# A change to a kernel

A Trainium2 kernel in raw Bass. Each change is traced through the code before it is run; then its result is given, and at the end why.

## The inputs

From the reference program:

~~~python
D_MODEL = 1024
BATCH = 1
SEQ = 1024
DEPTH = 1
HEAD_DIM = 64
N_SB_HEADS = 8
N_FOX_HEADS = 8
D_SB = N_SB_HEADS * HEAD_DIM
D_FOX = N_FOX_HEADS * HEAD_DIM
D_MIX = D_SB + D_FOX
D_IN = 3 * D_SB + 3 * D_FOX + D_MIX + N_FOX_HEADS
Q_BLOCK = 128
EPS = 1e-6
kernel_name = "hybrid_stickbreaking_fox_adaln"
_drawn_inputs = setup_inputs
def setup_inputs(seed: int = 0) -> dict:
    key = jax.random.key(seed)
    ks = jax.random.split(key, 12)
    x = jax.random.normal(ks[0], (BATCH, SEQ, D_MODEL), jnp.float32)
    c = jax.random.normal(ks[1], (BATCH, D_MODEL), jnp.float32)
    w_ada = jax.random.normal(ks[2], (DEPTH, D_MODEL, 3 * D_MODEL), jnp.float32) * (0.1 * D_MODEL ** -0.5)
    b_ada = jax.random.normal(ks[3], (DEPTH, 3 * D_MODEL), jnp.float32) * 0.02
    g_norm = 1.0 + 0.02 * jax.random.normal(ks[4], (DEPTH, D_MODEL), jnp.float32)
    w_in = jax.random.normal(ks[5], (DEPTH, D_MODEL, D_IN), jnp.float32) * (D_MODEL ** -0.5)
    b_f = (jnp.linspace(1.0, 6.0, N_FOX_HEADS, dtype=jnp.float32)[None, :]
           + 0.1 * jax.random.normal(ks[6], (DEPTH, N_FOX_HEADS), jnp.float32))
    g_grp = 1.0 + 0.02 * jax.random.normal(ks[7], (DEPTH, D_MIX), jnp.float32)
    w_out = jax.random.normal(ks[8], (DEPTH, D_MIX, D_MODEL), jnp.float32) * (D_MIX ** -0.5)
    g_final = 1.0 + 0.02 * jax.random.normal(ks[9], (D_MODEL,), jnp.float32)
    return {"x": x, "c": c, "w_ada": w_ada, "b_ada": b_ada, "g_norm": g_norm,
            "w_in": w_in, "b_f": b_f, "g_grp": g_grp, "w_out": w_out, "g_final": g_final}
def setup_inputs(seed=0):
    import zlib
    import numpy as np
    out = dict(_drawn_inputs(seed))
    spreads = {}
    factors = {'g_norm': 3.303, 'g_grp': 5.587, 'g_final': 2.848}
    for name, (base, spread) in spreads.items():
        noise = np.random.default_rng([zlib.crc32(name.encode()), seed]).standard_normal(out[name].shape)
        drawn = base * np.exp(spread * noise) if base else spread * noise
        out[name] = __import__('jax').numpy.asarray(drawn.astype(out[name].dtype))
    for name, factor in factors.items():
        out[name] = (out[name] * factor).astype(out[name].dtype)
    return out
~~~

## The kernel

This version passes the check below. Parts that the changes do not touch are left out, as marked.

~~~python
from contextlib import ExitStack
import numpy as np
import concourse.bass as bass
from concourse import mybir
def hybrid_trunk_kernel(nc, x, x_t, c, w_ada_t, const_cols, w_blocks, w_f, w_out, g_final, identity, out):
    fp32 = mybir.dt.float32
    fp32r = mybir.dt.float32r
    bf16 = mybir.dt.bfloat16
    ALU = mybir.AluOpType
    ACT = mybir.ActivationFunctionType
    P = 128
    SEQ, D = x.shape
    HD = 64
    DC = D // P
    TB = SEQ // P
    HALF = 512
    NHALF = SEQ // HALF
# ... lines 18 to 24 left out
    SCALE = HD ** -0.5
# ... lines 26 to 38 left out
    blocks = [(0, "q"), (0, "k"), (0, "v"), (-1, "f")]
    for p in range(PAIRS):
        if p + 1 < PAIRS:
            blocks += [(p + 1, "q"), (p + 1, "k"), (p, "g"), (p + 1, "v")]
        else:
# ... lines 44 to 50 stand in the diff
    k_units = [i for i, u in enumerate(units) if u[1] == "k"]
    def w_block(p, kind):
        t, j = p % 2, p // 2
        group = 6 + t if kind == "g" else 3 * t + "qkv".index(kind)
        return w_blocks[group * (N_TYPE // P) + j]
    first_pieces = [(0, 0), (0, 1), (0, 2)]
    for d in range(3, DC):
        first_pieces += [(1, d - 3), (0, d)]
    first_pieces += [(1, d) for d in range(DC - 3, DC)]
# ... lines 60 to 86 left out
    LO_UNITS = numbered([u for u in units if u[1] != "v"])
    LAST = PAIRS - 1
    Y_SPLIT = numbered([LAST - 1, LAST])
    jobs = [("w", h, m) for h in range(NHALF) for m in range(DC)]
    jobs += [("y", h, m) for m in range(LAST - 2) for h in range(NHALF)]
# ... lines 92 to 111 left out
    with ctx:
        def sb(name, shape, dt=fp32):
            return ctx.enter_context(nc.sbuf_tensor(name, shape, dt))
# ... lines 115 to 118 left out
        w_split_dram = nc.dram_tensor("w_split_scratch", (NHALF, 2, P, DC, HALF), fp32, kind="Internal").ap()
# ... lines 120 to 122 left out
        h_hi = sb("h_hi", [P, DC, SEQ], fp32r)
        w_raw = sb("w_raw", [P, DC, P])
        w_f_raw = sb("w_f_raw", [P, DC, 8])
        w_hi = sb("w_hi", [P, 2, DC, P], fp32r)
        w_lo = sb("w_lo", [P, 2, DC, P], fp32r)
        def sb_with_early(name, shape, early_shapes):
            base = (nc.sbuf_base + 31) // 32 * 32
            whole = sb(name, shape, fp32r)
# ... lines 131 to 140 left out
        h_lo, (_, x_rows) = sb_with_early("h_lo", [P, DC, SEQ], [[P, DC // 2, SEQ], [P, DC // 2, SEQ]])
# ... lines 142 to 145 left out
        work = sb("work", [P, 9, SEQ])
        U = [work[:, 0, :], work[:, 1, :]]
        R = [work[:, 2, :], work[:, 3, :]]
# ... lines 149 to 152 left out
        sq_sum = sb("sq_sum", [P, 2, SEQ])
        spare = sb("spare", [P, 2, HALF])
        gate_half = spare[:, 0, :]
        o_shift = spare[:, 1, :].rearrange("p (s n) -> p s n", s=2)
        ident = sb("ident", [P, P])
        ident_bf = sb("ident_bf", [P, P], bf16)
        mask_f = sb("mask_f", [P, 2, P])
# ... lines 160 to 166 stand in the diff
        g_grp_sb = small[:, 56:64]
# ... lines 168 to 173 stand in the diff
        rms_t = small[:, 128:144]
        ss_o = small[:, 144:160]
        b_f_sb = small[0:8, 64:65]
        row_max = small[:, 164:168]
        neg_max = small[:, 168:170]
        row_sum = small[:, 170:172]
        row_inv = small[:, 172:174]
        bf_neg = small[0:8, 174:175]
        ss_last = small[:, 175:176]
        psum = ctx.enter_context(nc.psum_tensor("psum", [P, 8, 512], fp32))
        PROJ = [psum[:, i, :] for i in range(8)]
        SCORE = [psum[:, 2, :], psum[:, 3, :], psum[:, 4, :]]
        TRANS = [psum[:, 5, :], psum[:, 6, :]]
        OUT = psum[:, 7, :]
# ... lines 188 to 202 left out
        s_ada = sem("s_ada")
        s_b1 = sem("s_b1")
        s_acol = sem("s_acol")
# ... lines 206 to 208 left out
        s_hhi = sem("s_hhi")
# ... lines 210 to 213 left out
        s_wraw = sem("s_wraw")
        s_wearly = [sem(f"s_wearly{i}") for i in range(3)]
        s_fzero = sem("s_fzero")
        s_whi = sem("s_whi")
        s_wlo = sem("s_wlo")
        s_proj = sem("s_proj")
# ... lines 220 to 270 left out
        s_fin = sem("s_fin")
        s_fsq = sem("s_fsq")
        s_done = sem("s_done")
        s_xr = [sem(f"s_xr{i}") for i in range(TB)]
# ... lines 275 to 281 stand in the diff
            return x_late[:, d, :] if th else work[:, d // 2, (d % 2) * HALF:(d % 2 + 1) * HALF]
        def x_room(th, d):
            return x_late[:, d:d + 2, :] if th else work[:, d // 2, :].rearrange("p (a n) -> p a n", a=2)
        def raw_of(b):
            return (w_raw[:], w_early[:, 0], w_early[:, 1], w_f_raw[:])[b] if b < N_FIRST else w_raw[:]
        def w_parts(b):
            if b in (2, 3):
                flat = stacks[:, 1, :, :, :].rearrange("p h s (c n) -> p (h s) c n", n=P)
                return flat[:, 2 * (b - 2)], flat[:, 2 * (b - 2) + 1]
            return w_hi[:, b % 2], w_lo[:, b % 2]
# ... lines 292 to 304 left out
        w_flat = w_raw[:].rearrange("p c n -> p (c n)")
# ... lines 306 to 326 left out
        def _(sp):
            sp.dma_start(CUM[0], c[0:1, :].partition_broadcast(P)).then_inc(s_c, 16)
            def load_w(b):
                sp.wait_ge(s_wlo, 1 if b == N_FIRST else b)
                sp.dma_start(w_raw[:], w_block(*blocks[b])).then_inc(s_wraw, 16)
            def load_ada(n):
                if n == 6:
                    sp.wait_ge(s_cact, 1)
                before = ada_slot_before(n)
                if before is not None:
                    sp.wait_ge(s_ada, before + 1)
# ... lines 338 to 340 left out
            def load_x(th, j):
                sp.dma_start(x_room(th, 2 * j),
                             x_t[th, 2 * j:2 * j + 2].rearrange("c p n -> p c n")).then_inc(s_x[4 * th + j], 16)
            for j in range(4):
# ... lines 345 to 350 stand in the diff
                sp.dma_start(x_rows[:, t, :], x_tiles[4 + t]).then_inc(s_xrow[t], 16)
            for n in range(2, 6):
                load_ada(n)
            for j in range(4):
# ... lines 355 to 357 left out
            load_w(N_FIRST)
            for n in range(2 * DC, 2 * DC + LATE_SLOTS):
                load_ada(n)
            def store_gate():
                sp.wait_ge(s_gate, 1)
                sp.dma_start(gate_dram.rearrange("a (b p) -> p (a b)", p=P), a_cols,
                             allow_slow_non_contiguous=True).then_inc(s_gst, 16)
            def load_job(n):
                kind, half, m = jobs[n]
                cols = slice(half * HALF, (half + 1) * HALF)
                slot = n % 2
                if (n - 1) // DC != n // DC and kind == "w":
# ... lines 370 to 372 left out
                    sp.dma_start(gate_half, gate_dram[0:1, cols].partition_broadcast(P)).then_inc(s_grow, 16)
# ... lines 374 to 381 left out
                sp.dma_start(R[slot][:, 0:HALF], src[:, cols]).then_inc(s_jld[slot], 16)
# ... lines 383 to 479 left out
        def _(pool):
            nc.gpsimd.memset(mask_f[:], 0.0).then_inc(s_mask, 1)
            nc.gpsimd.memset(w_parts(N_FIRST - 1)[0].bitcast(fp32), 0.0).then_inc(s_fzero, 1)
            pool.wait_ge(s_mask, 1)
            nc.gpsimd.affine_select(out=mask_f[:, 0, :], in_=mask_f[:, 0, :], compare_op=ALU.is_gt, fill=MASKED,
                                    base=0, pattern=[[-1, P]], channel_multiplier=1).then_inc(s_mask, 1)
# ... lines 486 to 504 stand in the diff
                piece, hi = R[slot][:, 0:HALF], R[slot][:, HALF:2 * HALF]
                pool.wait_ge(s_jld[slot], 16 * (n // 2 + 1))
                if kind == "w":
                    pool.wait_ge(s_grow, 16 * (half + 1))
                    nc.gpsimd.tensor_tensor(piece, piece, gate_half, ALU.mult).then_inc(s_jsc, 1)
                    pool.wait_ge(s_jsc, n + 1)
                nc.gpsimd.tensor_scalar(hi.bitcast(fp32r), piece, 1.0, 1.0, ALU.mult, ALU.mult).then_inc(s_jhi, 1)
                pool.wait_ge(s_jhi, n + 1)
                nc.gpsimd.tensor_tensor(piece.bitcast(fp32r), piece, hi, ALU.subtract).then_inc(s_jlo, 1)
            def split_quarter(k):
                width = SEQ // QUARTERS
                piece, hi = gate_half[:, 0:width], gate_half[:, width:2 * width]
                pool.wait_ge(s_qld, 16 * (k + 1))
                nc.gpsimd.tensor_scalar(hi.bitcast(fp32r), piece, 1.0, 1.0, ALU.mult, ALU.mult).then_inc(s_qhi, 1)
                pool.wait_ge(s_qhi, k + 1)
                nc.gpsimd.tensor_tensor(piece.bitcast(fp32r), piece, hi, ALU.subtract).then_inc(s_qlo, 1)
            def load_y_parts(m):
# ... lines 522 to 529 left out
                elif m < 4:
                    hi, lo = y_parts(m)
                    pool.dma_start(lo, y_split_dram[m, :, 0, :]).then_inc(s_ypl[m], 16)
                    pool.dma_start(hi, y_split_dram[m, :, 1, :]).then_inc(s_ypl[m], 16)
                else:
                    pool.dma_start(stacks[:, 1, 0, 0:2, :], y_split_dram[m]).then_inc(s_ypl[m], 16)
            def load_wo(kind, half):
                rows = slice(kind * DC // 2, (kind + 1) * DC // 2)
# ... lines 538 to 545 stand in the diff
                nc.gpsimd.tensor_tensor(U[g % 2][:, 0:n - 1], U[g % 2][:, 0:n - 1], R[g % 2][:, 1:n],
                                        ALU.mult).then_inc(s_prob, 1)
            def fx_probs(g):
                n = (g % TB + 1) * P
                pool.wait_ge(s_inv, FX_UNIT[g])
                nc.gpsimd.tensor_scalar(U[g % 2][:, 0:n], U[g % 2][:, 0:n], row_inv[:, g % 2:g % 2 + 1], 1.0,
                                        ALU.mult, ALU.mult).then_inc(s_prob, 1)
            def gate_pair(p):
                pool.wait_ge(s_pvd, (p + 1) * STEPS // 2)
                pool.wait_ge(s_plo, LO_UNITS[p, "g", 1])
                nc.gpsimd.tensor_tensor(G_T, G_T, O_T, ALU.mult).then_inc(s_y, 1)
            def add_squares(p):
                pool.wait_ge(s_sqa, p + 1)
                nc.gpsimd.tensor_tensor(sq_sum[:, p % 2, :], sq_sum[:, p % 2, :], VT, ALU.add).then_inc(s_sq, 1)
            split_w(N_FIRST)
            sb_probs(0)
            sb_probs(1)
            for g in range(UNITS):
# ... lines 564 to 572 left out
                b = N_FIRST + 4 * p + i // 4 + 1
                if i % 4 == 0 and b < len(blocks):
                    split_w(b)
                before = (p, i - 1)
                if before in JOB_AT:
                    do_job(JOB_AT[before])
                if before in QUARTER_AT:
                    split_quarter(QUARTER_AT[before])
# ... lines 581 to 586 left out
                if p == LAST:
# ... lines 588 to 593 left out
                    if i == 6:
                        pool.wait_ge(s_proj, len(units))
# ... lines 596 to 603 left out
                        pool.wait_ge(s_score, S_PIECE[LAST * STEPS + TB - 1, 1])
                        load_y_parts(5)
            pool.wait_ge(s_pvd, GROUPS)
            pool.wait_ge(s_t, T_ITEM["T", UNITS - 1, 1])
            nc.gpsimd.tensor_tensor(SQUARES, O_T, O_T, ALU.mult).then_inc(s_sq, 1)
# ... lines 609 to 615 stand in the diff
            nc.scalar.activation(CUM[1], CUM[0], ACT.Sigmoid).then_inc(s_csig, 1)
            act.wait_ge(s_ones, 1)
            nc.scalar.activation(root_first, ones, ACT.Sqrt)
            def x_squares():
                for d in range(DC):
                    if d % 2 == 0:
                        act.wait_ge(s_x[d // 2], 16)
                    if d >= 2:
                        act.wait_ge(s_xadd, max(1, d - 2))
                    nc.scalar.activation(x_sq[:, d % 2, :], x_tile(0, d), ACT.Square).then_inc(s_xsq, 1)
            def row_squares(t):
                act.wait_ge(s_xrow[t], 16)
                nc.scalar.activation(x_rows[:, t, :], x_rows[:, t, :], ACT.Square,
                                     accum_out=ss_x[:, 4 + t:5 + t]).then_inc(s_ssx, 1)
            def x_roots(h):
                act.wait_ge(s_rv, h + 1)
                nc.scalar.activation(rms_s[:, 4 * h:4 * h + 4], rms_v[:, 4 * h:4 * h + 4], ACT.Sqrt).then_inc(s_rs, 1)
            def roots_down(h):
                act.wait_ge(s_rdown, h + 1)
                nc.scalar.activation(roots[:, h, :], psum[:, ROOT_BANK[h], :], ACT.Copy).then_inc(s_rall, 1)
            def split_first_w(b):
                hi = w_parts(b)[0]
                if b == 0:
                    act.wait_ge(s_wraw, 16)
                else:
                    act.wait_ge(s_wearly[b - 1], 16)
                if blocks[b][1] == "f":
# ... lines 643 to 653 stand in the diff
                st = p % 2
                cols = slice(th * HALF, (th + 1) * HALF)
                if first:
                    act.wait_ge(s_proj, u + 1)
                if kind == "k":
                    for a in range(2):
                        src = bank[a * HD:(a + 1) * HD, :]
                        if a == 0 and first or a == 1 and second:
                            nc.scalar.activation(stacks[0:HD, st, a, 1, cols], src, ACT.Copy)
                            nc.scalar.activation(stacks[HD:P, st, a, 1, cols], src,
# ... lines 664 to 667 left out
                if kind == "q":
                    nc.scalar.activation(stacks[0:HD, st, 0, 0, cols], bank[0:HD, :], ACT.Copy, scale=SCALE)
                    nc.scalar.activation(stacks[0:HD, st, 1, 0, cols], bank[HD:P, :], ACT.Copy,
                                         scale=SCALE).then_inc(s_phi, 1)
                elif kind == "v":
                    if p >= 4:
                        act.wait_ge(s_sq, squares_added(p - 2))
                    nc.scalar.activation(VT[:, cols], bank, ACT.Copy).then_inc(s_phi, 1)
                elif kind == "g":
                    if p == LAST:
                        act.wait_ge(s_wlo, len(blocks))
# ... lines 679 to 682 left out
                    nc.scalar.activation(gate_of(p)[:, cols], bank, ACT.Sigmoid).then_inc(s_phi, 1)
                else:
                    nc.scalar.activation(CUM[1][0:8, cols], bank[F_LO:F_LO + 8, :], ACT.Copy).then_inc(s_phi, 1)
            def scores_out(g):
                for j, (a, e) in enumerate(pieces(g)):
                    if is_sb(g):
# ... lines 689 to 696 left out
                        nc.scalar.activation(R[g % 2][:, a:e], bank, ACT.Sigmoid, scale=-1.0).then_inc(s_sig, 1)
                if not is_sb(g):
                    n = (g % TB + 1) * P
                    act.wait_ge(s_max, FX_UNIT[g])
                    nc.scalar.activation(U[g % 2][:, 0:n], U[g % 2][:, 0:n], ACT.Exp, bias=neg_max[:, g % 2:g % 2 + 1],
# ... lines 702 to 712 left out
            def vt_out(p, j):
                n = T_ITEM["V", p, j]
                act.wait_ge(s_t, n)
                if (p, j) == (1, 0):
                    act.wait_ge(s_ada, 3 * DC)
                bank = TRANS[(n - 1) % 2].rearrange("p (b d) -> p b d", d=P)
                for a in range(2):
                    last = nc.scalar.activation(v_stack[:, p % 2, a, 4 * j:4 * j + 4, 0:HD],
                                                bank[:, :, a * HD:(a + 1) * HD], ACT.Copy)
                last.then_inc(s_thi, 1)
# ... lines 723 to 734 left out
            def last_squares():
                assert D == 2 ** (2 * (D.bit_length() // 2))
                t = TB - 1
                for half, done, sums in ((0, s_finh, ss_x[:, t:t + 1]), (1, s_fin, ss_last)):
                    act.wait_ge(done, 1 if half == 0 else TB)
                    place = (t % 2) * D + half * HALF
                    nc.scalar.activation(pt_hi[:].rearrange("p a n -> p (a n)")[:, place:place + HALF],
                                         RES[t][:, half * HALF:(half + 1) * HALF], ACT.Square, scale=D ** -0.5,
# ... lines 743 to 746 left out
            def final_square(t):
                act.wait_ge(s_fin, t + 1)
                nc.scalar.activation(pt_hi[:].rearrange("p a n -> p (a n)")[:, (t % 2) * D:(t % 2 + 1) * D], RES[t],
                                     ACT.Square, accum_out=ss_x[:, t:t + 1]).then_inc(s_fsq, 1)
# ... lines 751 to 774 stand in the diff
                act.wait_ge(s_plo, LO_UNITS[-1, "f", 1])
                nc.scalar.activation(CUM[1][0:8, :], G_T[0:8, :], ACT.Abs, bias=b_f_sb).then_inc(s_fa, 1)
                act.wait_ge(s_fa, 1)
                nc.scalar.activation(CUM[1][0:8, :], CUM[1][0:8, :], ACT.Exp, scale=-1.0).then_inc(s_fa, 1)
                act.wait_ge(s_fa, 2)
# ... lines 780 to 786 stand in the diff
                p, i = g // STEPS, g % STEPS
                u = 2 * N_FIRST + 8 * p + i // 2
                if p == LAST and i == SUMS_AT + 1:
                    act.wait_ge(s_rv, 3)
# ... lines 791 to 805 left out
                if i % 2 == 1 and u < len(units):
                    proj_out(u, second=False)
                if i % 2 == 0 and 2 * N_FIRST < u < len(units) + 1:
# ... lines 809 to 825 left out
        def _(dve):
            refined = [0]
            def inverse_root(y, v, s, t, number):
# ... lines 829 to 832 left out
                nc.vector.tensor_tensor(t, y, y, ALU.mult).then_inc(s_rn, 1)
                dve.wait_ge(s_rn, steps + 2)
                nc.vector.tensor_tensor(t, t, v, ALU.mult).then_inc(s_rn, 1)
                dve.wait_ge(s_rn, steps + 3)
                nc.vector.tensor_scalar(t, t, -0.5, 1.5, ALU.mult, ALU.add).then_inc(s_rn, 1)
                dve.wait_ge(s_rn, steps + 4)
                nc.vector.tensor_tensor(y, y, t, ALU.mult).then_inc(s_rn, 1)
                dve.wait_ge(s_rn, steps + 5)
                refined[0] += 5
            def mean_square(v, ss, n):
                nc.vector.tensor_scalar(v, ss, 1.0 / n, EPS, ALU.mult, ALU.add).then_inc(s_rv, 1)
            def x_roots(h):
                if h == 0:
                    dve.wait_ge(s_xsum, 1)
                    mean_square(rms_v[:, 0:4], psum[:, SUM_BANK, 0:4], D)
                else:
                    dve.wait_ge(s_ssx, 4)
                    mean_square(rms_v[:, 4:8], ss_x[:, 4:8], D)
                dve.wait_ge(s_rv, h + 1)
                inverse_root(rms_y[:, 4 * h:4 * h + 4], rms_v[:, 4 * h:4 * h + 4], rms_s[:, 4 * h:4 * h + 4],
                             rms_t[:, 4 * h:4 * h + 4], h + 1)
                for t in range(4):
                    last = nc.vector.tensor_scalar(root_diag[:, 1 - h, t * P:(t + 1) * P], ident[:],
                                                   rms_y[:, 4 * h + t:4 * h + t + 1], None, ALU.mult)
                last.then_inc(s_diag, 1)
# ... lines 858 to 864 left out
            nc.vector.tensor_tensor(CUM[0], CUM[0], CUM[1], ALU.mult).then_inc(s_cact, 1)
            dve.wait_ge(s_cact, 1)
            def ada_column(n):
                stage = ada_stage(n)
                dve.wait_ge(s_wa[ada_slot(n)], 16 * ada_loads(n))
                col = ada_column_of(n)
# ... lines 871 to 886 stand in the diff
                dve.wait_ge(s_x[4 * th + d // 2], 16)
                dve.wait_ge(s_acol, d + 1)
                if n >= 2:
                    dve.wait_ge(s_hlo, n - 1)
                nc.vector.scalar_tensor_tensor(out=spare[:, n % 2, :], in0=x_tile(th, d), scalar=a_cols[:, d:d + 1],
                                               in1=roots[:, th, :], op0=ALU.mult, op1=ALU.mult).then_inc(s_xscaled, 1)
            def h_lo_piece(n):
# ... lines 894 to 900 stand in the diff
                p, kind, th = units[u]
                bank = PROJ[proj_bank(u)]
                st = p % 2
                cols = slice(th * HALF, (th + 1) * HALF)
                if kind == "v":
                    return
                if kind == "k":
                    for a in range(2):
                        if a == 0 and first or a == 1 and second:
# ... lines 910 to 913 left out
                            for half in range(2):
                                last = nc.vector.tensor_tensor(
                                    stacks[half * HD:(half + 1) * HD, st, a, 2, cols], bank[a * HD:(a + 1) * HD, :],
                                    stacks[0:HD, st, a, 1, cols].bitcast(fp32), ALU.subtract)
                            if a == 1:
                                last.then_inc(s_plo, 1)
# ... lines 920 to 923 left out
                if kind == "q":
                    for a in range(2):
                        last = nc.vector.scalar_tensor_tensor(
                            out=stacks[HD:P, st, a, 0, cols], in0=bank[a * HD:(a + 1) * HD, :], scalar=SCALE,
                            in1=stacks[0:HD, st, a, 0, cols].bitcast(fp32), op0=ALU.mult, op1=ALU.subtract)
                    last.then_inc(s_plo, 1)
                elif kind == "g":
                    gate = gate_of(p)[:, cols]
                    nc.vector.scalar_tensor_tensor(out=gate, in0=bank, scalar=g_grp_sb[:, p_col(p):p_col(p) + 1],
                                                   in1=gate, op0=ALU.mult, op1=ALU.mult).then_inc(s_plo, 1)
                else:
                    nc.vector.tensor_tensor(G_T[0:8, cols], bank[0:8, :], CUM[1][0:8, cols],
                                            ALU.add).then_inc(s_plo, 1)
            def p_col(p):
                return (p % 2) * (PAIRS // 2) + p // 2
            def scores_out(g):
                n = (g % TB + 1) * P
                if is_sb(g):
                    dve.wait_ge(s_sig, SB_PIECE[g, len(pieces(g)) - 1])
                    nc.vector.tensor_tensor_scan(R[g % 2][:, 0:n][:, ::-1], R[g % 2][:, 0:n][:, ::-1],
                                                 R[g % 2][:, 0:n][:, ::-1], 1.0, ALU.mult,
# ... lines 945 to 953 left out
                for j, (a, e) in enumerate(pieces(g)):
                    dve.wait_ge(s_score, S_PIECE[g, j])
                    nc.vector.tensor_tensor_reduce(
                        out=U[slot][:, a:e], in0=SCORE[(S_PIECE[g, j] - 1) % 3][:, 0:e - a],
                        in1=CUM[unit(g)[1]][:, a:e], scale=1.0, scalar=LOWEST, op0=ALU.add, op1=ALU.max,
# ... lines 959 to 965 left out
            def values_out(q):
# ... lines 967 to 972 left out
                nc.vector.tensor_tensor(O_T[a * HD:(a + 1) * HD, qb * P:(qb + 2) * P], OUT[0:HD, 0:2 * P],
                                        o_shift[a * HD:(a + 1) * HD, q % 2, :], ALU.add).then_inc(s_pvd, 1)
            def vt_out(p, j):
# ... lines 976 to 978 left out
                for a in range(2):
                    last = nc.vector.tensor_tensor(v_stack[:, p % 2, a, 4 * j:4 * j + 4, HD:P],
                                                   bank[:, :, a * HD:(a + 1) * HD],
                                                   v_stack[:, p % 2, a, 4 * j:4 * j + 4, 0:HD].bitcast(fp32),
                                                   ALU.subtract)
                last.then_inc(s_tfree, 1)
            def squares_out(p):
# ... lines 986 to 989 left out
                cols = slice((p % 2) * TB, (p % 2 + 1) * TB)
                nc.vector.tensor_tensor(ss_o[:, cols], TRANS[(n - 1) % 2][:, 0:TB], ss_o[:, cols],
                                        ALU.add).then_inc(s_tfree, 1)
            def pt_out(g):
                for j, (a, e) in enumerate(tgroups(g)):
# ... lines 995 to 998 left out
                    nc.vector.tensor_tensor(pt_lo[:, a:e, q0:q0 + P], bank, pt_hi[:, a:e, q0:q0 + P].bitcast(fp32),
                                            ALU.subtract).then_inc(s_tfree, 1)
            def sb_part_out(n):
# ... lines 1002 to 1006 left out
                nc.vector.scalar_tensor_tensor(out=half, in0=PROJ[n % 2], scalar=rms_y[:, t:t + 1], in1=half,
                                               op0=ALU.mult, op1=ALU.add).then_inc(s_osb, 1)
            def forget_sums():
                nc.vector.tensor_scalar(bf_neg, b_f_sb, -1.0, None, ALU.mult).then_inc(s_f, 1)
                dve.wait_ge(s_f, 1)
                dve.wait_ge(s_fa, 1)
                nc.vector.tensor_scalar(G_T[0:8, :], G_T[0:8, :], -1.0, bf_neg, ALU.mult, ALU.add).then_inc(s_f, 1)
# ... lines 1014 to 1017 left out
                nc.vector.tensor_tensor_scan(CUM[0][0:8, :], G_T[0:8, :], CUM[1][0:8, :], 0.0, ALU.add,
                                             ALU.add).then_inc(s_f, 1)
            def split_y(m, source):
                hi, lo = y_parts(m)
                n = Y_SPLIT[m]
                nc.vector.tensor_copy(hi, source).then_inc(s_yhi, 1)
                dve.wait_ge(s_yhi, n)
                nc.vector.tensor_tensor(lo, source, hi.bitcast(fp32), ALU.subtract).then_inc(s_ylo, 1)
# ... lines 1026 to 1032 stand in the diff
                    dve.wait_ge(s_xadd, d - 1)
                nc.vector.tensor_tensor(root_diag[:, 0, :], x_sq[:, 0, :] if d == 1 else root_diag[:, 0, :],
# ... lines 1035 to 1055 stand in the diff
                p, i = g // STEPS, g % STEPS
                if g + 1 < UNITS and not is_sb(g + 1):
                    inverse_sum(g + 1)
                u = 2 * N_FIRST + 8 * p + i // 2
                if p == LAST and i > SB_FROM:
# ... lines 1061 to 1070 left out
                if p == 0 and i == GATE_FROM + DC:
                    dve.wait_ge(s_ada, 3 * DC)
                    nc.vector.scalar_tensor_tensor(out=a_cols[:], in0=ada[:, 2 * DC:3 * DC], scalar=1.0,
                                                   in1=b_ada_sb[:, 2 * DC:3 * DC], op0=ALU.add,
                                                   op1=ALU.add).then_inc(s_gate, 1)
# ... lines 1076 to 1090 left out
                if i % 2 == 1 and u < len(units):
                    proj_out(u, second=False)
                if i % 2 == 0 and 2 * N_FIRST < u < len(units) + 1:
# ... lines 1094 to 1097 left out
            nc.vector.tensor_tensor(GATE_LAST, GATE_LAST, O_T, ALU.mult).then_inc(s_y, 1)
# ... lines 1099 to 1105 left out
            def add_parts(t):
# ... lines 1107 to 1113 left out
                if t == TB - 1:
                    for half, in_psum, done in ((0, s_oph, s_finh), (1, s_op, s_fin)):
                        dve.wait_ge(in_psum, 1 if half == 0 else TB)
                        nc.vector.scalar_tensor_tensor(out=tile[:, half, :], in0=psum[:, 2 * (t % 4) + half, :],
                                                       scalar=rms_y[:, TB + t:TB + t + 1], in1=tile[:, half, :],
                                                       op0=ALU.mult, op1=ALU.add).then_inc(done, 1)
                    return
                nc.vector.scalar_tensor_tensor(out=tile, in0=psum[:, 2 * (t % 4):2 * (t % 4) + 2, :],
                                               scalar=rms_y[:, TB + t:TB + t + 1], in1=tile, op0=ALU.mult,
                                               op1=ALU.add).then_inc(s_fin, 1)
            def mean_of_tile(t):
                if t == TB - 1:
                    dve.wait_ge(s_fsq, TB + 1)
                    nc.vector.scalar_tensor_tensor(out=row_max[:, t % 2:t % 2 + 1], in0=ss_x[:, t:t + 1], scalar=EPS,
                                                   in1=ss_last, op0=ALU.add, op1=ALU.add).then_inc(s_rv, 1)
# ... lines 1129 to 1131 left out
            def final_norm(t):
# ... lines 1133 to 1135 left out
                for cols in [slice(0, D)] if t < TB - 1 else [slice(0, HALF), slice(HALF, D)]:
                    nc.vector.scalar_tensor_tensor(out=RES[t][:, cols], in0=RES[t][:, cols],
                                                   scalar=row_inv[:, slot:slot + 1], in1=CUM[1][:, cols],
                                                   op0=ALU.mult, op1=ALU.mult).then_inc(s_done, 1)
# ... lines 1140 to 1148 left out
        def _(pe):
            pe.wait_ge(s_id, 16)
            def sum_x_squares():
                pe.wait_ge(s_xadd, DC - 1)
                for t in range(4):
                    last = nc.tensor.matmul(psum[:, SUM_BANK, t:t + 1], root_diag[:, 0, t * P:(t + 1) * P], ones,
                                            start=True, stop=True)
                last.then_inc(s_xsum, 1)
            def spread_roots(th):
                pe.wait_ge(s_diag, th + 1)
                nc.tensor.matmul(psum[:, ROOT_BANK[th], :], ones_square[:], root_diag[:, 1 - th, :], start=True,
                                 stop=True).then_inc(s_rdown, 1)
            def first_piece(n):
                th, d = first_pieces[n]
                cols = slice(th * HALF, (th + 1) * HALF)
# ... lines 1164 to 1173 stand in the diff
                    nc.tensor.matmul(bank, hi, h_hi[:, d, cols], start=(d == 0), stop=False)
                    if blocks[b][1] != "f":
                        nc.tensor.matmul(bank, lo, h_hi[:, d, cols], start=False, stop=False)
                    if d == DC - 1:
                        pe.wait_ge(s_hlo, n + 1)
                        nc.tensor.matmul(bank, hi, h_lo[:, d, cols], start=False, stop=True).then_inc(s_proj, 1)
# ... lines 1180 to 1187 stand in the diff
                b = block_no[p, kind]
                bank = PROJ[proj_bank(u)]
                cols = slice(th * HALF, (th + 1) * HALF)
                if first == 0:
                    pe.wait_ge(s_wlo, b + 1)
                    earlier = [v for v in range(u) if proj_bank(v) == proj_bank(u)]
                    if earlier:
                        before = units[earlier[-1]]
                        if before[1] == "v":
                            pe.wait_ge(s_phi, earlier[-1] + 1)
                        else:
                            pe.wait_ge(s_plo, LO_UNITS[before])
                for c_ in range(first, last_chunk):
                    hi, lo = (w[:, c_, :] for w in w_parts(b))
                    nc.tensor.matmul(bank, hi, h_hi[:, c_, cols], start=(c_ == 0), stop=False)
                    nc.tensor.matmul(bank, hi, h_lo[:, c_, cols], start=False, stop=False)
                    last = nc.tensor.matmul(bank, lo, h_hi[:, c_, cols], start=False, stop=(c_ == DC - 1))
                if last_chunk == DC:
                    last.then_inc(s_proj, 1)
            def scores(g):
# ... lines 1208 to 1211 left out
                if g == 2:
                    pe.wait_ge(s_phi, unit_no[0, "v", 0] + 1)
                if g == 4 or g % STEPS == 0 and g > 0:
                    pe.wait_ge(s_plo, LO_UNITS[p, "k", 1])
                for j, (c0, c1) in enumerate(pieces(g)):
                    n = S_PIECE[g, j]
                    bank = SCORE[(n - 1) % 3]
                    if n > 3:
                        before = piece_list[n - 4]
                        if is_sb(before[0]):
                            pe.wait_ge(s_sig, SB_PIECE[before])
                        else:
                            pe.wait_ge(s_logit, FX_PIECE[before])
                    diagonal = c1 == (qb + 1) * P
                    nc.tensor.matmul(bank[:, 0:c1 - c0], q, stacks[:, p % 2, a, 1, c0:c1], start=True, stop=False)
                    last = nc.tensor.matmul(bank[:, 0:c1 - c0], q, stacks[:, p % 2, a, 2, c0:c1], start=False,
                                            stop=not diagonal)
                    if diagonal:
                        last = nc.tensor.matmul(bank[:, c1 - c0 - P:c1 - c0], ident_bf[:],
                                                mask_bf[:, 0 if is_sb(g) else 1, :], start=False, stop=True)
                    last.then_inc(s_score, 1)
# ... lines 1233 to 1237 left out
            def transpose_v(p, j):
                pe.wait_ge(s_phi, unit_no[p, "v", j] + 1)
# ... lines 1240 to 1242 left out
                for k in range(4):
                    last = nc.tensor.transpose(bank[:, k * P:(k + 1) * P],
                                               VT[:, (4 * j + k) * P:(4 * j + k + 1) * P], ident[:])
                last.then_inc(s_t, 1)
            def transpose_probs(g):
# ... lines 1248 to 1250 left out
                for j, (a, e) in enumerate(tgroups(g)):
                    bank = next_bank(("T", g, j))
                    for k in range(a, e):
                        last = nc.tensor.transpose(bank[:, (k - a) * P:(k - a + 1) * P],
                                                   U[g % 2][:, k * P:(k + 1) * P], ident[:])
                    last.then_inc(s_t, 1)
            def sum_squares(p):
# ... lines 1258 to 1260 left out
                for t in range(TB):
                    last = nc.tensor.matmul(bank[:, t:t + 1], squares[:, t * P:(t + 1) * P], ones, start=True, stop=True)
                last.then_inc(s_t, 1)
            def values(q):
# ... lines 1265 to 1267 left out
                if q == 0:
                    pe.wait_ge(s_phi, unit_no[0, "v", 1] + 1)
                if q >= 1:
                    pe.wait_ge(s_pvd, q)
                for k in range(qb + 2):
                    c0 = 0 if k <= qb else P
                    for n, src in enumerate((pt_hi, pt_lo)):
                        last = nc.tensor.matmul(OUT[:, c0:2 * P], v_stack[:, p % 2, a, k, :], src[:, k, c0:2 * P],
                                                start=(k == 0 and n == 0), stop=(k == qb + 1 and n == 1))
                last.then_inc(s_pv, 1)
            def out_products(bank, kind, t, half, pairs):
                for j in pairs:
                    m = kind * (PAIRS // 2) + j
                    hi, lo = y_parts(2 * j + kind)
                    yh, yl = hi[:, t * P:(t + 1) * P], lo[:, t * P:(t + 1) * P]
                    cols = slice(half * HALF, (half + 1) * HALF)
                    for k, (y_, w_) in enumerate(((yh, h_hi), (yh, h_lo), (yl, h_hi))):
                        last = nc.tensor.matmul(psum[:, bank, :], y_, w_[:, m, cols], start=(j == 0 and k == 0),
                                                stop=(j == PAIRS // 2 - 1 and k == 2))
                return last
# ... lines 1288 to 1301 left out
            def fx_part(t, pairs):
# ... lines 1303 to 1314 left out
                for half in range(2):
                    last = out_products(2 * (t % 4) + half, 1, t, half, pairs)
                    if t == TB - 1 and half == 0:
                        last.then_inc(s_oph, 1)
                if pairs[-1] == PAIRS // 2 - 1:
                    last.then_inc(s_op, 1)
            pe.wait_ge(s_ones, 1)
# ... lines 1322 to 1328 stand in the diff
            scores(0)
            scores(1)
            transpose_v(0, 0)
            for g in range(UNITS):
                p, i = g // STEPS, g % STEPS
                u = 2 * N_FIRST + 8 * p + i // 2
                if 0 < g and u < len(units) and (p + 1 < PAIRS or i < 4):
# ... lines 1336 to 1363 left out
def kernel(x, c, w_ada, b_ada, g_norm, w_in, b_f, g_grp, w_out, g_final):
    import concourse.bacc as bacc
    from concourse.bass_utils import run_bass_kernel_spmd
    def columns(v):
        return np.ascontiguousarray(np.asarray(v).reshape(-1, 128).T)
# ... lines 1369 to 1378 left out
    consts = np.ascontiguousarray(np.concatenate([columns(b_ada), columns(g_norm), columns(g_grp), b_f_rows], 1))
# ... lines 1380 to 1398 left out
~~~

## The check

Each version is built for the chip and then run in the instruction-level simulator with its race detector on. The run must end, and the outputs must be finite and agree with the reference within bounds. A version can fail by a data race, a semaphore race, a deadlock, NaN or inf, wrong values, a read of memory that it has not written, or a refusal by the build. The simulator fills memory that was never written with NaN and refuses most reads of bytes that still belong to an earlier tile. The race detector takes semaphore waits and drains, with what follows from them, as order. Queue order serves between TensorE's matmuls and transposes, except in the row-tile case below; on another engine it does not order a compute instruction's write after an earlier compute instruction's read, whatever the distance. It also counts as data races, when nothing orders them, two engines on one PSUM bank and 32-partition quadrant, reads included; two matmuls from different row tiles of one tiling mode into one bank and quadrant; and two Pool instructions in which different Q7 cores both read or both write the same 16 partitions, the cores being counted from each operand's start partition. A wait on an engine's compute instruction covers its earlier compute instructions. Most reads of SBUF or PSUM bytes last written under another tensor's name are refused, padding included.

## Change 1, to the kernel above

~~~diff
--- before.py
+++ after.py
@@ -44,7 +44,8 @@
             blocks += [(p, "g")]
     N_FIRST = 4
     F_LO = 32
-    units = [(p, kind, h) for h in range(NHALF) for p, kind in blocks[:N_FIRST]]
+    units = [(p, kind, 0) for p, kind in blocks[:N_FIRST]]
+    units += [(p, kind, 1) for p, kind in (blocks[0], blocks[3], blocks[1], blocks[2])]
     units += [(p, kind, h) for p, kind in blocks[N_FIRST:] for h in range(NHALF)]
     block_no = {b: i for i, b in enumerate(blocks)}
     unit_no = {u: i for i, u in enumerate(units)}
@@ -160,7 +161,7 @@
         mask_bf = sb("mask_bf", [P, 2, P], bf16)
         ones_square = sb("ones", [P, P])
         ones = ones_square[:, 0:1]
-        small = sb("small", [P, 192])
+        small = sb("small", [P, 200])
         ada = small[:, 0:24]
         b_ada_sb = small[:, 24:48]
         g_norm_sb = small[:, 48:56]
@@ -168,6 +169,7 @@
         a_cols = small[:, 176:184]
         root_first = small[:, 184:185]
         ss_x = small[:, 72:80]
+        shift = small[:, 192:200]
         rms_v = small[:, 80:96]
         rms_s = small[:, 96:112]
         rms_y = small[:, 112:128]
@@ -275,7 +277,7 @@
         s_store = [sem(f"s_store{i}") for i in range(TB)]
         block = ctx.enter_context(nc.Block())
         def proj_bank(u):
-            return (2, 3, 4, 5, 0, 1, 7, 6)[u] if u < 2 * N_FIRST else u % 2
+            return (2, 3, 4, 5, 0, 6, 1, 7)[u] if u < 2 * N_FIRST else u % 2
         SUM_BANK = 0
         ROOT_BANK = (1, 6)
         def x_tile(th, d):
@@ -345,6 +347,7 @@
                 load_x(0, j)
             for n in range(2):
                 load_ada(n)
+            sp.dma_start(w_raw[:], w_block(0, "q")).then_inc(s_wraw, 16)
             sp.dma_start(w_early[:, 0], w_block(0, "k")).then_inc(s_wearly[0], 16)
             sp.dma_start(w_early[:, 1], w_block(0, "v")).then_inc(s_wearly[1], 16)
             for t in range(4):
@@ -486,19 +489,13 @@
             nc.gpsimd.affine_select(out=mask_f[:, 1, :], in_=mask_f[:, 1, :], compare_op=ALU.is_ge, fill=MASKED,
                                     base=0, pattern=[[-1, P]], channel_multiplier=1).then_inc(s_mask, 1)
             def split_w(b):
-                if b >= N_FIRST:
-                    before = b - N_FIRST if b < N_FIRST + 2 else b - 2
-                    pool.wait_ge(s_proj, unit_no[blocks[before] + (1,)] + 1)
+                before = b - N_FIRST if b < N_FIRST + 2 else b - 2
+                pool.wait_ge(s_proj, unit_no[blocks[before] + (1,)] + 1)
                 hi, lo = w_parts(b)
-                if b >= N_FIRST:
-                    pool.wait_ge(s_wraw, 16 * (b - N_FIRST + 2))
-                    nc.gpsimd.tensor_scalar(hi, w_raw[:], 1.0, 1.0, ALU.mult, ALU.mult).then_inc(s_whi, 1)
+                pool.wait_ge(s_wraw, 16 * (b - N_FIRST + 2))
+                nc.gpsimd.tensor_scalar(hi, w_raw[:], 1.0, 1.0, ALU.mult, ALU.mult).then_inc(s_whi, 1)
                 pool.wait_ge(s_whi, b + 1)
-                if blocks[b][1] == "f":
-                    nc.gpsimd.tensor_tensor(hi[:, :, F_LO:F_LO + 8], raw_of(b), hi[:, :, 0:8].bitcast(fp32),
-                                            ALU.subtract).then_inc(s_wlo, 1)
-                    return
-                nc.gpsimd.tensor_tensor(lo, raw_of(b), hi.bitcast(fp32), ALU.subtract).then_inc(s_wlo, 1)
+                nc.gpsimd.tensor_tensor(lo, w_raw[:], hi.bitcast(fp32), ALU.subtract).then_inc(s_wlo, 1)
             def do_job(n):
                 kind, half, m = jobs[n]
                 slot = n % 2
@@ -538,8 +535,6 @@
                 cols = slice(half * HALF, (half + 1) * HALF)
                 pool.dma_start(h_lo[:, rows, cols], w_split_dram[half, 0, :, rows, :]).then_inc(s_wol[2 * kind + half], 16)
                 pool.dma_start(h_hi[:, rows, cols], w_split_dram[half, 1, :, rows, :]).then_inc(s_wol[2 * kind + half], 16)
-            for b in range(N_FIRST):
-                split_w(b)
             def sb_probs(g):
                 n = (g % TB + 1) * P
                 pool.wait_ge(s_scan, SB_UNIT[g])
@@ -609,7 +604,6 @@
         @block.scalar
         def _(act):
             act.dma_start(ident[:], identity).then_inc(s_id, 16)
-            act.dma_start(w_raw[:], w_block(0, "q")).then_inc(s_wraw, 16)
             act.dma_start(small[:, 24:65], const_cols).then_inc(s_const, 16)
             act.dma_start(w_f_raw[:], w_f).then_inc(s_wearly[2], 16)
             act.wait_ge(s_c, 16)
@@ -643,11 +637,19 @@
                     act.wait_ge(s_fzero, 1)
                     hi = hi[:, :, 0:8]
                 nc.scalar.activation(hi, raw_of(b), ACT.Copy).then_inc(s_whi, 1)
+            def norm_columns(d):
+                act.wait_ge(s_b1, 1)
+                act.wait_ge(s_ada, 2 * d + 2)
+                nc.scalar.activation(shift[:, d:d + 1], ada[:, d:d + 1], ACT.Identity, bias=b_ada_sb[:, d:d + 1])
+                nc.scalar.activation(a_cols[:, d:d + 1], ada[:, DC + d:DC + d + 1], ACT.Identity,
+                                     bias=b_ada_sb[:, DC + d:DC + d + 1],
+                                     scale=g_norm_sb[:, d:d + 1]).then_inc(s_acol, 1)
             def h_piece(n):
                 th, d = first_pieces[n]
                 act.wait_ge(s_xscaled, n + 1)
+                act.wait_ge(s_acol, d + 1)
                 nc.scalar.activation(h_hi[:, d, th * HALF:(th + 1) * HALF], spare[:, n % 2, :], ACT.Identity,
-                                     bias=ada[:, d:d + 1]).then_inc(s_hhi, 1)
+                                     bias=shift[:, d:d + 1]).then_inc(s_hhi, 1)
             def proj_out(u, first=True, second=True):
                 p, kind, th = units[u]
                 bank = PROJ[proj_bank(u)]
@@ -751,24 +753,28 @@
                 act.wait_ge(s_rv, 5 + t)
                 nc.scalar.activation(row_sum[:, t % 2:t % 2 + 1], row_max[:, t % 2:t % 2 + 1],
                                      ACT.Sqrt).then_inc(s_rs, 1)
+            x_squares()
+            norm_columns(0)
+            x_roots(0)
             split_first_w(0)
-            x_squares()
             split_first_w(1)
-            x_roots(0)
+            roots_down(0)
             split_first_w(2)
-            row_squares(0)
-            row_squares(1)
-            roots_down(0)
             split_first_w(3)
+            norm_columns(1)
             for n in range(2 * DC):
-                if n == 1:
-                    row_squares(2)
-                    row_squares(3)
-                if n == 2:
-                    x_roots(1)
                 if first_pieces[n] == (1, 0):
                     roots_down(1)
                 h_piece(n)
+                if n == 0:
+                    row_squares(0)
+                    row_squares(1)
+                    row_squares(2)
+                    row_squares(3)
+                if n == 1:
+                    x_roots(1)
+                if n + 2 < 2 * DC and first_pieces[n + 2][0] == 0:
+                    norm_columns(first_pieces[n + 2][1])
             for u in range(N_FIRST):
                 proj_out(u)
             def forget_sums():
@@ -780,7 +786,7 @@
                 nc.scalar.activation(CUM[1][0:8, :], CUM[1][0:8, :], ACT.Ln, bias=1.0).then_inc(s_fa, 1)
             scores_out(0)
             scores_out(1)
-            for u in (4, 7, 5, 6):
+            for u in range(N_FIRST, 2 * N_FIRST):
                 proj_out(u)
             vt_out(0, 0)
             for g in range(UNITS):
@@ -871,16 +877,17 @@
                 nc.vector.tensor_tensor_reduce(out=stage, in0=stage, in1=CUM[0], scale=1.0, scalar=0.0,
                                                op0=ALU.mult, op1=ALU.add,
                                                accum_out=ada[:, col:col + 1]).then_inc(s_ada, 1)
-            def norm_columns(d):
-                dve.wait_ge(s_ada, 2 * d + 2)
-                nc.vector.tensor_tensor(ada[:, d:d + 1], ada[:, d:d + 1], b_ada_sb[:, d:d + 1], ALU.add)
-                nc.vector.scalar_tensor_tensor(out=a_cols[:, d:d + 1], in0=ada[:, DC + d:DC + d + 1],
-                                               scalar=b_ada_sb[:, DC + d:DC + d + 1], in1=g_norm_sb[:, d:d + 1],
-                                               op0=ALU.add, op1=ALU.mult).then_inc(s_acol, 1)
             dve.wait_ge(s_const, 16)
-            nc.vector.tensor_scalar(b_ada_sb[:, DC:2 * DC], b_ada_sb[:, DC:2 * DC], 1.0, None,
-                                    ALU.add).then_inc(s_b1, 1)
-            dve.wait_ge(s_b1, 1)
+            nc.vector.scalar_tensor_tensor(out=b_ada_sb[:, DC:2 * DC], in0=b_ada_sb[:, DC:2 * DC], scalar=1.0,
+                                           in1=g_norm_sb, op0=ALU.add, op1=ALU.mult).then_inc(s_b1, 1)
+            def split_first_w(b):
+                hi, lo = w_parts(b)
+                dve.wait_ge(s_whi, b + 1)
+                if blocks[b][1] == "f":
+                    nc.vector.tensor_tensor(hi[:, :, F_LO:F_LO + 8], raw_of(b), hi[:, :, 0:8].bitcast(fp32),
+                                            ALU.subtract).then_inc(s_wlo, 1)
+                    return
+                nc.vector.tensor_tensor(lo, raw_of(b), hi.bitcast(fp32), ALU.subtract).then_inc(s_wlo, 1)
             def scale_x(n):
                 th, d = first_pieces[n]
                 dve.wait_ge(s_rall, th + 1)
@@ -894,7 +901,7 @@
                 th, d = first_pieces[n]
                 dve.wait_ge(s_hhi, n + 1)
                 cols = slice(th * HALF, (th + 1) * HALF)
-                nc.vector.scalar_tensor_tensor(out=h_lo[:, d, cols], in0=spare[:, n % 2, :], scalar=ada[:, d:d + 1],
+                nc.vector.scalar_tensor_tensor(out=h_lo[:, d, cols], in0=spare[:, n % 2, :], scalar=shift[:, d:d + 1],
                                                in1=h_hi[:, d, cols].bitcast(fp32), op0=ALU.add,
                                                op1=ALU.subtract).then_inc(s_hlo, 1)
             def proj_out(u, first=True, second=True):
@@ -1026,7 +1033,6 @@
             def columns(d):
                 ada_column(2 * d)
                 ada_column(2 * d + 1)
-                norm_columns(d)
             for d in range(1, DC):
                 dve.wait_ge(s_xsq, d + 1)
                 if d >= 2:
@@ -1035,21 +1041,29 @@
                                         x_sq[:, d % 2, :], ALU.add).then_inc(s_xadd, 1)
             columns(0)
             x_roots(0)
+            split_first_w(0)
+            split_first_w(1)
+            scale_x(0)
             columns(1)
-            scale_x(0)
-            for n in range(2 * DC):
+            scale_x(1)
+            h_lo_piece(0)
+            split_first_w(2)
+            split_first_w(3)
+            columns(2)
+            scale_x(2)
+            h_lo_piece(1)
+            x_roots(1)
+            for n in range(2, 2 * DC):
                 if n + 1 < 2 * DC:
                     scale_x(n + 1)
                 h_lo_piece(n)
-                if n == 0:
-                    x_roots(1)
                 if n + 2 < 2 * DC and first_pieces[n + 2][0] == 0:
                     columns(first_pieces[n + 2][1])
             for u in (0, 1, 3):
                 proj_out(u)
             scores_out(0)
             scores_out(1)
-            for u in (4, 7, 5):
+            for u in range(N_FIRST, 2 * N_FIRST):
                 proj_out(u)
             vt_out(0, 0)
             for g in range(UNITS):
@@ -1164,10 +1178,9 @@
                 pe.wait_ge(s_hhi, n + 1)
                 if (th, d) == (1, 0):
                     pe.wait_ge(s_rall, 2)
-                last = None
-                for b in range(N_FIRST):
-                    u = N_FIRST * th + b
-                    bank = PROJ[proj_bank(u)]
+                order = [block_no[units[u][0:2]] for u in range(N_FIRST * th, N_FIRST * (th + 1))]
+                for b in order:
+                    bank = PROJ[proj_bank(unit_no[blocks[b] + (th,)])]
                     if n == 0:
                         pe.wait_ge(s_wlo, b + 1)
                     hi, lo = (w[:, d, :] for w in w_parts(b))
@@ -1180,8 +1193,8 @@
                 if d == DC - 1:
                     return
                 pe.wait_ge(s_hlo, n + 1)
-                for b in range(N_FIRST):
-                    bank = PROJ[proj_bank(N_FIRST * th + b)]
+                for b in order:
+                    bank = PROJ[proj_bank(unit_no[blocks[b] + (th,)])]
                     nc.tensor.matmul(bank, w_parts(b)[0][:, d, :], h_lo[:, d, cols], start=False, stop=False)
             def proj(u, first, last_chunk):
                 p, kind, th = units[u]
@@ -1322,7 +1335,7 @@
             sum_x_squares()
             spread_roots(0)
             for n in range(2 * DC):
-                if n == 2:
+                if n == 3:
                     spread_roots(1)
                 first_piece(n)
             pe.wait_ge(s_maskb, 2)
~~~

### Trace

1. Hunks in diff order.
 - `units`: second half becomes q, f, k, v (u = 4..7).
 - `small` grows 192 to 200 columns; new `shift` = columns 192:200.
 - `proj_bank`: u4→0, u5→6, u6→1, u7→7.
 - SP now issues the `w_raw` load of block (0,"q"); the ACT copy of it is removed.
 - Pool `split_w` handles only b >= 4; its startup loop is removed.
 - ACT gains `norm_columns(d)` (waits `s_b1`, `s_ada`; writes `shift`, `a_cols`; increments `s_acol`). `h_piece` uses `shift`. Startup order is rearranged.
 - ACT's `proj_out` loop is now u = 4..7.
 - DVE loses `norm_columns`; `b_ada_sb[:, 8:16]` becomes (b+1)*g; it gains `split_first_w`. `h_lo_piece` uses `shift`. Startup order is rearranged.
 - PE `first_piece` uses `order`; `spread_roots(1)` moves from n == 2 to n == 3.

2. Space and new names. `small` grows by 8*4 = 32 bytes per partition, which is slight. `shift[:, d]` is written by ACT just before the `a_cols` instruction that increments `s_acol`. `h_piece` waits `s_acol, d + 1`, and `h_lo_piece` waits `s_hhi, n + 1` from a later ACT instruction. Every read of `shift` is covered.

3. Does the new algebra match? Formerly (ada + b + 1)*g. Now the bias is (b+1)*g and the scale is g, so ACT gives g*ada + (b+1)*g, the same value. Both operands are [P, 1] and fp32, which ACTIVATE accepts. `s_b1` follows `s_const` on DVE, so b and g have landed before ACT reads them.

4. Banks. For th = 1 the units use 0, 6, 1, 7. SUM_BANK 0 and ROOT_BANK 1 were read early: DVE waits `s_xsum`, ACT waits `s_rdown`. Bank 6 holds the second root broadcast. At (1, 0) PE has `pe.wait_ge(s_rall, 2)`, which covers ACT's reads of banks 1 and 6. DVE's read of bank 0 precedes `s_diag`, for which PE has waited. `order` for th = 1 is blocks [0, 3, 1, 2], and `unit_no[blocks[b] + (1,)]` gives u = 4, 5, 6, 7, so completions follow unit numbers and the plain ranges in `proj_out` agree.

5. Weight splits. DVE waits `s_whi, b + 1`, incremented by ACT after the hi write; for "f", ACT waits `s_fzero` first, so the Pool memset precedes both. Pool's `split_w(4)` waits `s_proj` for unit (0,"q",1), u = 4, so value 5. PE got there only past `s_wlo` 4. The Pool increments of `s_wlo` and `s_whi` therefore come after those of DVE and ACT.

6. `x_rows` lies in the early storage of `h_lo`. Could DVE overwrite it too soon? ACT issues the four `row_squares` after h_piece(0) and before h_piece(1). Every `h_lo_piece(n)` with n >= 1 waits for `s_hhi` of at least 2, which covers them. Piece 0 is d = 0; `x_rows` is the second of two equal early tensors, though the placing code is left out.

7. Startup by hand. `first_pieces` = (0,0), (0,1), (0,2), (1,0), (0,3), (1,1), (0,4), and so on.
 - ACT: x_squares; norm_columns(0) waits `s_ada` 2; x_roots(0); splits 0 and 1; roots_down(0) makes `s_rall` 1; splits 2 and 3; norm_columns(1) waits `s_ada` 4.
 - DVE: columns(0) makes `s_ada` 2; x_roots(0); splits 0 and 1; scale_x(0); columns(1) makes `s_ada` 4; scale_x(1) waits `s_acol` 2. These meet.
 - ACT n = 0: h_piece(0), row squares, then norm_columns(2) waits `s_ada` 6. DVE: h_lo_piece(0), splits 2 and 3, columns(2) makes `s_ada` 6; scale_x(2) waits `s_acol` 3 and `s_hlo` 1. These meet too.
 - ACT n = 1: h_piece(1), x_roots(1); piece 3 is (1,0), so no column. DVE: h_lo_piece(1), x_roots(1), which makes `s_diag` 2.

8. Next trip on DVE, n = 2. The order is `scale_x(3)`, `h_lo_piece(2)`, `columns(3)`. Piece 3 has th = 1, so `dve.wait_ge(s_rall, th + 1)` wants 2. Who supplies it? `roots_down(1)` on ACT, which runs when `first_pieces[n] == (1, 0)`, that is ACT's n = 3.

9. Can ACT reach n = 3? At n = 2 it runs h_piece(2) (`s_xscaled` 3, available). Then `first_pieces[4]` = (0, 3) makes it call `norm_columns(3)`, whose `act.wait_ge(s_ada, 2 * d + 2)` wants 8. DVE has produced 6. Ada columns 6 and 7 come from `columns(3)`, queued on DVE behind `scale_x(3)`. The cycle is DVE `s_rall` 2 → ACT behind `s_ada` 8 → DVE. The replaced DVE `norm_columns` ran after its own `ada_column` calls and put no such wait on ACT.

10. PE, independently. `spread_roots(1)` now runs after `first_piece(2)`. That piece has d = 2, not 7, so it reaches `pe.wait_ge(s_hlo, n + 1)`, wanting 3. The third `s_hlo` increment is from `h_lo_piece(2)`, again behind `scale_x(3)`. `roots_down(1)` itself waits `s_rdown, 2`, which only `spread_roots(1)` gives. So there is a second cycle, DVE → ACT → PE → DVE; with the call at n == 2 PE issued it before piece 2's wait.

11. Could unseen lines break either cycle? The printed bodies, `scale_x`, ACT's `norm_columns` and `roots_down`, and PE's `first_piece`, hold the waits of these cycles, and pieces 3 and 2 reach them. The printed increment of `s_ada` is the one in `ada_column`, and `s_ada, 3 * DC` is used as the count of all 24 columns, so no spare increment fits. The increments of `s_rall` and `s_hlo` are in `roots_down` and `h_lo_piece` alone.

12. Weighing. Accesses before the stall were found ordered, and the new ACT and DVE operands look legal. Two wait cycles are fixed by queue order on every schedule, and both stop DVE at `scale_x(3)` with `s_rall` at 1. The forecast is that the kernel hangs early in startup, before any output is stored.

Verdict before the run: it deadlocks (chance of passing: 2 in 100).

### Result

The version deadlocked.

~~~text
DeadlockException: Deadlock detected!
simulate(): machine quiescent with 20 timeline(s) still parked — deadlock:
  Core 0: DVE waits for ACT, ACT waits for DVE.
  Core 0: DVE is stuck at I-2743 (EventSemaphore, just before kernel.py:898): s_rall (Sem119) is 1 and must be >= 2. ACT I-1114 (Activation, kernel.py:629) would add 1, but comes 2 instructions after I-1111, where ACT is stuck.
  Core 0: ACT is stuck at I-1111 (Activation, kernel.py:643): s_ada (Sem133) is 6 and must be >= 8. DVE I-9290 (ISA, kernel.py:877) would add 1, but comes 5 instructions after I-2743, where DVE is 
~~~

## Trying a fix

Steps 8 to 10 found it. DVE's s_rall 1, needing 2, is `scale_x(3)`; ACT's s_ada 6, needing 8, is `norm_columns(3)`, before `roots_down(1)`. The message is cut inside its account of ACT. Step 10's PE cycle has the same remedy: `h_lo_piece(2)` and `columns(3)` before `scale_x(3)`.

~~~diff
--- before.py
+++ after.py
@@ -1054,5 +1054,8 @@
             h_lo_piece(1)
             x_roots(1)
-            for n in range(2, 2 * DC):
+            h_lo_piece(2)
+            columns(3)
+            scale_x(3)
+            for n in range(3, 2 * DC):
                 if n + 1 < 2 * DC:
                     scale_x(n + 1)
~~~

`h_lo_piece(2)` brings s_hlo to 3, so PE reaches `spread_roots(1)`; `columns(3)` brings s_ada to 8, so ACT reaches `roots_down(1)`. Then s_rall becomes 2 and `scale_x(3)` runs. Counts stay unchanged, and the loop from 3 repeats no call. The remaining risk is a load wait or an aliased early buffer in left-out lines, or a later fault that the hang hid. A pass is more likely than not. Chance of passing: 80 in 100.

The patched version passed the check.

The pass confirms that both wait cycles are gone in the simulator; the patched version was not run on a chip. It cures the fault: every wait stays, and the change's moves all remain. It gives up one prefetch, as `scale_x(3)` now follows `h_lo_piece(2)` and `columns(3)`. Neither of those two moves was run alone. The left-out load and placing lines, named as the risk, raised nothing.

## Why change 1 failed

The rule is that a wait fails on every schedule if an increment it still needs, with no other to stand in for it, is queued behind another wait of the same cycle; it follows from the code and the message. Before the change, `norm_columns` ran on DVE after its own `ada_column` calls, and `spread_roots(1)` stood ahead of piece 2's wait. The Trainium skill's hang debugging page lists unsatisfiable waits as a cause of kernel hangs, and its PSUM page gives ACT and DVE strict FIFO queues, so a chip would hang too.

The trace in hindsight. The forecast was right. Steps 8 and 9 decided it, and step 7's counts of 2, 4 and 6 hold when recounted. Step 10's second cycle through PE is sound on the printed code, though the message names only DVE and ACT; the patched version keeps PE's `if n == 3:` and passes because `h_lo_piece(2)` now comes before `scale_x(3)`. Step 11 infers from the count `3 * DC` that no left-out line adds to `s_ada`; the message's value bears that out. Step 6 leans on left-out placing code; the failing run got past `h_lo_piece(0)` and `h_lo_piece(1)` before it stalled, and the patched version ran all the pieces and passed.

To carry over. When a computation moves to another engine's queue, walk the engines' loops together and check that each new wait's increment is not queued behind a wait that the moved side, or a third engine, must satisfy later; do so especially where loop prefetches meet a hand-placed call such as `spread_roots(1)`.
